# A change to a kernel

A Trainium2 kernel in raw Bass. Each change is traced through the code before it is run; then its result is given, and at the end why.

## The inputs

From the reference program:

~~~python
D_MODEL = 2048
BATCH = 1
SEQ = 256
DEPTH = 1
MEM_LEN = 256
N_BRANCH = 4
MIX_WIDTH = D_MODEL // 4
NSA_HEAD_DIM = 64
NSA_HEADS = MIX_WIDTH // NSA_HEAD_DIM
NSA_KV_GROUPS = 2
NSA_GQA = NSA_HEADS // NSA_KV_GROUPS
NSA_N_BRANCH = 3
NSA_CMP_LEN = 32
NSA_CMP_STRIDE = 16
NSA_SEL_BLOCK = 64
NSA_N_SEL = 16
NSA_WINDOW = 512
NSA_Q_BLOCK = 128
NSA_FORCE_SCORE = 1e6
HGRN_HEAD_DIM = 128
HGRN_HEADS = MIX_WIDTH // HGRN_HEAD_DIM
HGRN_CHUNK = 64
HGRN_F_MIN = 1e-6
POOL_WINDOWS = (2, 4, 8, 16)
POOL_GROUPS = 4
POOL_GROUP_DIM = MIX_WIDTH // POOL_GROUPS
SG_CHUNK = 128
SG_HEADS = 4
SG_HEAD_DIM = MIX_WIDTH // SG_HEADS
X_HEADS = 4
X_HEAD_DIM = 128
X_WIDTH = X_HEADS * X_HEAD_DIM
D_FF = 5632
CONV_WIDTH = 3
LN_EPS = 1e-5
NEG_INF = -1e30
DEEPNORM_ALPHA = (2 * DEPTH) ** 0.25
DEEPNORM_BETA = (8 * DEPTH) ** -0.25
W_IN_COLS = sum(IN_SPLITS)
N_MEM = 256
MLSTM_WIDTH = D_MODEL // 2
MLSTM_HEADS = 4
MLSTM_HEAD_DIM = MLSTM_WIDTH // MLSTM_HEADS
MLSTM_CHUNK = 64
def setup_inputs(seed=0):
    out = dict(first_inputs(seed))
    for name, value in second_inputs(seed + 1).items():
        if name != "x":
            out[name + "_2"] = value
    return out
def setup_inputs(seed=0):
    import zlib
    import numpy as np
    out = dict(_drawn_inputs(seed))
    spreads = {}
    factors = {'nsa_cmp_pos': 2.89,
     'hgrn_norm_g': 6.471,
     'pool_scale': 4.862,
     'sg_ln_g': 8.0,
     'sg_ln_b': 8.0,
     'sg_b': 5.568,
     'mem_ln_g': 8.0,
     'mem_ln_b': 7.231,
     'ffn_conv_b': 8.0,
     'conv_b_2': 8.0,
     'mh_g_2': 8.0,
     'rel_bias_2': 3.138}
    for name, (base, spread) in spreads.items():
        noise = np.random.default_rng([zlib.crc32(name.encode()), seed]).standard_normal(out[name].shape)
        drawn = base * np.exp(spread * noise) if base else spread * noise
        out[name] = jnp.asarray(drawn.astype(out[name].dtype))
    for name, factor in factors.items():
        out[name] = (out[name] * factor).astype(out[name].dtype)
    return out
~~~

## The kernel

This version passes the check below. Parts that the changes do not touch are left out, as marked.

~~~python
import itertools
from contextlib import ExitStack, contextmanager
import numpy as np
import concourse.bass as bass
from concourse import mybir
F32 = mybir.dt.float32
F32R = mybir.dt.float32r
ALU = mybir.AluOpType
ACT = mybir.ActivationFunctionType
AX = mybir.AxisListType.X
P = 128
T = 256
NT = T // P
# ... lines 14 to 57 left out
KV1_COLS, GATE_COLS, SPARSE_GATES = 280, 8, 24
KV1_BLOCK = [("F", 0, P, 0, 0), ("F", P, P, 0, T), ("F", 2 * P, SPARSE_GATES, 0, 2 * T)]
# ... lines 60 to 69 left out
ROW_TILES = 3
ROW_AT, ROW_N = {}, [0] * ROW_TILES
for _t, _name, _r in ROWS:
    ROW_AT[_name] = (_t, ROW_N[_t])
    ROW_N[_t] += _r
# ... lines 75 to 81 left out
    core = np.concatenate([ident, tri, ones], 1)
# ... lines 83 to 104 left out
    at, n = {}, 0
    for k, v in parts.items():
        at[k] = (n, n + v.shape[1])
# ... lines 108 to 112 left out
    def at(self, key, k=1):
        self.n[key] = self.n.get(key, 0) + k
        return self.n[key] + self.off.get(key, 0)
# ... lines 116 to 142 left out
def two_blocks(nc, a, tables, out):
    tab_at, _ = shape_tables()
    ctx = ExitStack()
    with ctx:
        def place(name, at, shape, dt=F32):
# ... lines 148 to 169 left out
        core = place("core", C0, [P, 3 * P])
        pcol = place("pcol", C0 + 3 * P * 4, [P, ROW_TILES, P])
        ident, tri, ones = (core[:, P * j:P * j + P] for j in range(3))
        prow = place("prow", Y1 + 26 * KB, [P, ROW_TILES, P])
# ... lines 174 to 187 left out
        n_gate = place("n_gate", Y1 + 24 * KB, [P, NT, 24])
# ... lines 189 to 192 left out
        n_gt = place("n_gt", Y1 + 16 * KB, [SPARSE_GATES, T])
# ... lines 194 to 278 left out
        ps = ctx.enter_context(nc.psum_tensor("ps", [P, 8 * 512], F32))
        PC = 2048
        PT_ = 3072
        PO = 3584
        TURN_AT = (PT_, PC)
        CROSS_TURN_AT = ((PT_, 0), (1024, 1536))
        FLIP_AT = (PT_, PO, PC)
# ... lines 286 to 299 left out
        block_saved = sem("block_saved")
# ... lines 301 to 308 left out
        operand = sem("operand")
        core_in = sem("core_in")
        params_in = sem("params_in")
        params_turned = sem("params_turned")
# ... lines 313 to 325 left out
        shifted = sem("shifted")
        mapped = sem("mapped")
# ... lines 328 to 369 left out
        OPERANDS = ["turn_params", "nsa", "xa0", "xa1", "gates2", "ml0", "ml1", "di0", "di1"]
# ... lines 371 to 379 left out
        def col(name, c=0, n=1):
            t, r = ROW_AT[name]
            return pcol[:, t, r + c:r + c + n]
# ... lines 383 to 429 left out
        behind_sparse = Shadow("hgrn", "merge", [*narrow_blocks(g_q), *narrow_blocks(g_k), ("T", g_v), ("T", g_g),
                                                 *narrow_blocks(p_c), ("T", s_u), ("T", s_v)] + [("T", None)] * (4 * NB))
        behind_lstm = Shadow("mlstm1", "out2", [*narrow_blocks(l_in[1][0]), *narrow_blocks(l_in[1][1]), ("T", l_in[1][2]), ("T", l_in[1][3]),
                                                *(b for d in d_in for b in (*narrow_blocks(d[0]), *narrow_blocks(d[1]), ("T", d[2])))])
        block = ctx.enter_context(nc.Block())
# ... lines 435 to 592 left out
        def _(act):
# ... lines 594 to 620 left out
            def mapping(*ins):
                act.wait_ge(shifted, w.at("shifted"))
                for n, (dst, src, fn) in enumerate(ins):
                    x = act.activation(dst, src, fn)
                    if n == len(ins) - 1:
                        x.then_inc(mapped, 1)
# ... lines 627 to 674 left out
            def fill(shadow, k):
                hi(min(at_unit[0] + SLOTS, shadow.end) - w.n["unit"])
                while shadow is behind_sparse and gates[0] < (at_unit[0] - BASE["gates"]) // CB:
                    save_gates()
                at_unit[0] = shadow.upto(at_unit[0], k)
# ... lines 680 to 716 left out
            mapping((n_gate[:, :, :], n_gate[:, :, :], ACT.Sigmoid))
            act.wait_ge(block_saved, 5)
# ... lines 719 to 1038 left out
        def _(pe):
# ... lines 1040 to 1131 left out
            def narrow_column(hi=act_h, first_of=None):
                for half in range(2):
                    b = w.at("block")
                    pe.wait_ge(block_saved, b - 2)
                    narrow_products(2, hi, ((w.n["block"] - 1) % 2) * 1024, first_of if half == 0 else None)
            def column(parts=F_BLOCK, units=4, hi=act_h, lo=act_l, first_of=None, chunk=0, last=True, turning=None):
# ... lines 1138 to 1140 left out
                elif w.n["block"] > 2:
                    pe.wait_ge(block_saved, b - 2)
                products(parts, units, hi, lo, ((w.n["block"] - 1) % 2) * 1024, first_of=first_of, chunk=chunk,
                         last=last, turning=turning)
            def gate_columns():
                b = w.at("block")
                pe.wait_ge(block_saved, b - 2)
# ... lines 1148 to 1155 left out
            def fill(shadow, k):
                for unit in range(w.n["unit"], shadow.upto(w.n["unit"], k)):
                    n, u = shadow.place(unit)
                    kind, place = shadow.blocks[n]
                    if u == 0:
                        b = w.at("block")
                        if b - 2 <= FIRST_GATE or shadow is not behind_sparse:
                            pe.wait_ge(block_saved, b - 2)
                        else:
                            pe.wait_ge(gate_done, b - 2 - FIRST_GATE)
                    bank = ((w.n["block"] - 1) % 2) * 1024
                    if kind == "N":
                        narrow_products(u + 1, act_h, bank, begin=u)
                    else:
                        products(T_BLOCK, u + 1, act_h, act_l, bank, begin=u, last=u == CB - 1)
            def saved():
                pe.wait_ge(block_saved, w.now("block"))
            def mm(o, left, right, start, stop):
                return pe.matmul(o, left, right, start=start, stop=stop, skip_group_check=True)
            def turn(o, src, n=P):
                k = src.shape[0]
                return pe.matmul(o, src, ident[0:k, 0:k], start=True, stop=True, is_transpose=True, skip_group_check=True)
            def flip(name, q, bank=None):
                src = mtok if name == "memory" else tok
                pe.wait_ge(normed, w.at("normed", NT))
                if bank is None:
                    bank = 2048 + (q % 2) * 1024
                    if q > 1:
                        pe.wait_ge(piece_ready, pieces(name, q - 1))
                for c in range(CB):
                    for h in range(NT):
                        x = turn(ps[:, bank + c * T + h * P:bank + c * T + h * P + P], src[:, q, h, c * P:c * P + P])
                x.then_inc(flipped, 1)
            def flip_tile(name, i):
                q, h = i % NB, i // NB
                bank = FLIP_AT[i % 3]
                pe.wait_ge(normed, w.at("normed"))
                if i >= 3:
                    pe.wait_ge(piece_ready, pieces(name, i - 2))
                for c in range(CB):
                    x = turn(ps[:, bank + c * P:bank + c * P + P], tok[:, q, h, c * P:c * P + P])
                x.then_inc(flipped, 1)
            def tile_unit(unit, h, hi, lo, bank, chunk, first, last):
                slot = (unit - 1) % SLOTS
                for k in range(CB):
                    for n, (wt, op) in enumerate(((whi, hi), (whi, lo), (wlo, hi))):
                        x = mm(ps[:, bank + h * UNIT:bank + h * UNIT + UNIT], op[:, chunk + k, h * P:h * P + P], wt[:, slot, k, :],
                               first and k + n == 0, last and k == CB - 1 and n == 2)
                return x
            EARLY = ((0,), (1,), (2,), (3,))
            def stay_warm(bank, n):
                for _ in range(n):
                    mm(ps[:, bank:bank + 3 * P], ident, core[:, :], True, True)
            def turn_probs(s, heads, keys, banks=TURN_AT):
                if w.n.get("turned", 0) and banks is TURN_AT:
                    pe.wait_ge(turned_saved, w.now("turned"))
                for kt in range(-(-keys // P)):
                    kn = min(keys, P)
                    w.at("turned")
                    for j in range(heads):
                        o = banks[kt] + j * P
                        x = turn(ps[0:kn, o:o + P], s[:, j, kt * P:kt * P + kn])
                    x.then_inc(turned, 1)
            def probs_kept():
                pe.wait_ge(turned_saved, w.now("turned"))
            def turn_rows(src, blocks, bank=PC):
                pe.wait_ge(left_ready, w.at("left"))
                for j, (o, n, c) in enumerate(blocks):
                    x = turn(ps[:, bank + o:bank + o + P], src[:, n, c * P:c * P + P])
                x.then_inc(result_ready, 1)
            def make_bias(n, bank):
                first, heads = BIAS_HEADS[n]
                pe.wait_ge(small_in, 16 * SMALL["bias"])
                for h in range(heads):
                    x = mm(ps[:, bank + h * 512:bank + h * 512 + SKEW], b_rel[:, first + h:first + h + 1].to_broadcast([REL, P]),
                           b_hot[:, :], True, True)
                x.then_inc(bias_made, 1)
            pe.wait_ge(core_in, 16)
            stay_warm(1024, 2)
            w.at("block")
            halved_products(0, act_h, act_l, "x")
            products(F_BLOCK, 4, act_h, act_l, 0, first_of="x", begin=IN_HALVES)
            column()
            column(KV1_BLOCK, turning=("memory", EARLY))
            narrow_column(alt_h, "memory")
            pe.wait_ge(block_saved, w.now("block") - 2)
            for h in range(NT):
                turn(ps[:, PO + h * SPARSE_GATES:PO + (h + 1) * SPARSE_GATES], n_gt[:, h * P:h * P + P])
            for v in range(2):
                for h in range(NT):
                    x = turn(ps[:, PT_ + v * T + h * P:PT_ + v * T + h * P + P], n_vt[:, v, h * P:h * P + P])
            x.then_inc(result_ready, 1)
            w.at("block")
            pe.wait_ge(params_in, 16 * len(ROWS))
# ... lines 1250 to 1256 stand in the diff
            halves = [slice(64 * g, 64 * g + 64) for g in range(2)]
# ... lines 1258 to 1263 stand in the diff
                           l == 0, l == 31)
            x.then_inc(result_ready, 1)
            fill(behind_sparse, 1)
            pe.wait_ge(left_ready, w.at("left"))
            for g in range(2):
                r = slice(64 * g, 64 * g + 64)
                for qt in range(NT):
                    for br in range(3):
                        n = NCMP if br == 0 else P * (qt + 1)
                        keys = n_kc[r, 0:NCMP] if br == 0 else n_kv[r, br + 1, 0:n]
                        for j in range(4):
                            x = mm(ps[:, PC + j * T:PC + j * T + n], n_q[r, j, qt * P:qt * P + P], keys, True, True)
                        x.then_inc(result_ready, 1)
                        fill(behind_sparse, 2)
                        pe.wait_ge(left_ready, w.at("left"))
                        turn_probs(n_s, 4, n)
                        fill(behind_sparse, 1)
                        probs_kept()
                        for j in range(4):
                            o = ps[64 * (j % 2):64 * (j % 2) + 64, PO + (j // 2) * P:PO + (j // 2) * P + P]
                            for kt in range(-(-n // P)):
                                kn = min(n, P)
                                v = n_vc[0:NCMP, g, :] if br == 0 else n_v[:, br - 1, kt, 64 * g:64 * g + 64]
                                x = mm(o, v, n_pt[0:kn, kt, j * P:j * P + P], br == 0 and j < 2, br == 2 and kt == qt)
                    x.then_inc(result_ready, 1)
            for l in range(-1, 7):
                fill(behind_sparse, 4 if l < 0 else 3)
                pe.wait_ge(left_ready, w.at("left"))
                for h in range(4):
                    for n in range(NT):
                        c = h * T + n * P
                        kk = g_k[:, h, n * P:n * P + P] if l < 0 else g_kh[:, c:c + P]
                        qq = g_q[:, h, n * P:n * P + P] if l < 0 else g_qh[:, c:c + P]
                        x = mm(ps[:, PC + c:PC + c + P], kk, qq, True, True)
                x.then_inc(result_ready, 1)
            fill(behind_sparse, 3)
            pe.wait_ge(left_ready, w.at("left"))
            for h in range(4):
                x = mm(ps[:, PC + h * P:PC + h * P + P], g_kh[:, h * T:h * T + P], g_qh[:, h * T + P:h * T + T], True, True)
            x.then_inc(result_ready, 1)
            fill(behind_sparse, 2)
            pe.wait_ge(left_ready, w.at("left"))
            for n in range(NT):
                for h in range(4):
                    o = ps[:, PC + n * 512 + h * P:PC + n * 512 + h * P + P]
                    x = mm(o, g_a[:, h, n, :], g_v[:, n, h * P:h * P + P], h == 0, n == 0)
                    if n:
                        x = mm(o, g_p[:, h * P:h * P + P], g_v[:, 0, h * P:h * P + P], False, True)
            x.then_inc(result_ready, 1)
            fill(behind_sparse, 3)
            turn_rows(g_t[:, :].rearrange("p (n c) -> p n c", n=NT), [(c * T + n * P, n, c) for c in range(4) for n in range(NT)])
            fill(behind_sparse, 4)
            pe.wait_ge(left_ready, w.at("left"))
            for g in range(4):
                x = mm(ps[:, PC + g * T:PC + g * T + T], p_w[:, g, :], p_b[:, g, :], g % 2 == 0, True)
            x.then_inc(result_ready, 1)
            fill(behind_sparse, 4)
            pe.wait_ge(left_ready, w.at("left"))
            for g in range(4):
                x = turn(ps[:, PC + g * P:PC + g * P + P], s_w[:, g, :])
            x.then_inc(result_ready, 1)
            fill(behind_sparse, 3)
            pe.wait_ge(left_ready, w.at("left"))
            for n in range(NT):
                for g in range(4):
                    o = n * 512 + g * P
                    x = mm(ps[:, PC + o:PC + o + P], s_wt[:, g, :], s_v[:, n, g * P:g * P + P], g == 0, True)
            x.then_inc(result_ready, 1)
            fill(behind_sparse, 4)
            turn_rows(s_o, [(c * T + n * P, n, c) for c in range(4) for n in range(NT)])
            while w.n["unit"] < behind_sparse.end:
                fill(behind_sparse, 4)
            pe.wait_ge(piece_ready, pieces("branches"))
            for n in range(4):
                for cb in range(NB):
                    if n == 3 and cb > 1:
                        flip("mixed", cb - 2)
                    column(T_BLOCK, units=1, hi=alt_h, lo=alt_l, chunk=n * CB)
            flip("mixed", 2)
            def last_column(name, hi, lo):
# ... lines 1344 to 1503 left out
            answers = (PO, 512)
# ... lines 1505 to 1528 left out
            pe.wait_ge(block_saved, b - 2)
# ... lines 1530 to 1537 left out
            for h in range(NT):
                for c in range(3):
                    if h == 0:
                        pe.wait_ge(lo_done, first + c)
                        b = w.at("block")
                        if c < 2:
                            pe.wait_ge(block_saved, b - 2)
# ... lines 1545 to 1561 left out
            pe.wait_ge(block_saved, w.now("block") - 1)
# ... lines 1563 to 1571 left out
            for g in range(2):
# ... lines 1573 to 1578 left out
                for qt in range(NT):
# ... lines 1580 to 1595 left out
                    for j in range(2):
                        for kt in range(qt + 1):
                            x = mm(ps[:, PO + j * T:PO + j * T + T], l_pt[:, kt, j * P:j * P + P],
# ... lines 1599 to 1602 left out
            for g in range(2):
# ... lines 1604 to 1607 left out
                for qt in range(NT):
# ... lines 1609 to 1629 left out
                    for j in range(4):
                        for kt in range(qt + 1):
                            x = mm(ps[:, PO + j * P:PO + j * P + P], v[:, kt, j * P:j * P + P],
# ... lines 1633 to 1644 left out
            for head in range(4):
                b = w.at("block")
                pe.wait_ge(block_saved, b - 2)
# ... lines 1648 to 1652 left out
                pe.wait_ge(block_saved, b - 1)
# ... lines 1654 to 1701 left out
        def _(dve):
# ... lines 1703 to 1729 left out
            def lo_to(unit):
                lo(max(0, unit - w.n.get("rounded", 0)))
            def link(ins):
                ins.then_inc(dve_step, 1)
                dve.wait_ge(dve_step, w.at("step"))
            def tell(name, ins):
                told[0] += 1
                assert after(name) == told[0], name
                ins.then_inc(operand, 1)
                dve.wait_ge(operand, told[0])
            ahead = [0]
            def to_act(ins):
                ins.then_inc(shifted, 1)
                lo_to(ahead[0])
                dve.wait_ge(mapped, w.at("mapped"))
            def before(unit):
                lo_to(unit + SLOTS - 1)
                ahead[0] = unit + SLOTS
# ... lines 1748 to 1752 left out
            def copy(dst, src):
                return dve.tensor_copy(dst, src)
            def tt(dst, x, y, op):
                return dve.tensor_tensor(dst, x, y, op)
            def split(hi, low, src, name=None, piece=False):
                link(copy(hi, src))
# ... lines 1759 to 1762 left out
                elif name:
                    tell(name, x)
# ... lines 1765 to 1776 left out
            def kept(ins):
                ins.then_inc(block_saved, 1)
                dve.wait_ge(block_saved, w.now("block"))
# ... lines 1780 to 1794 left out
            def catch_up(shadow):
                while stored[0] < shadow.complete(at_unit[0]) and shadow.blocks[stored[0]][1] is not None:
# ... lines 1797 to 1799 left out
                    else:
                        kept(copy(dst[:, :, :], two(arrived(4))))
                    stored[0] += 1
            def fill(shadow, k):
                lo_to(at_unit[0])
                catch_up(shadow)
                ahead[0] = min(at_unit[0] + SLOTS, shadow.end)
                lo_to(ahead[0] - 1)
                at_unit[0] = shadow.upto(at_unit[0], k)
            def softmax(s, heads, n, gate=None, floor=False, weight=None, src=None):
# ... lines 1810 to 1814 left out
                to_act(tt(s, src, wide(m, n), ALU.subtract))
# ... lines 1816 to 1847 left out
            def deviation():
                for h in range(NT):
                    link(dve.bn_aggr(mv[:, h, :], bst[:, h, :]))
                to_act(dve.tensor_scalar(rstd[:, :], mv[:, :, 1], EPS, None, ALU.add))
# ... lines 1852 to 1877 left out
            def tile_deviation(h):
                link(dve.bn_aggr(mv[:, h, :], bst[:, h, :]))
                to_act(dve.tensor_scalar(rstd[:, h:h + 1], mv[:, h, 1:2], EPS, None, ALU.add))
                link(dve.reciprocal(rstd[:, h:h + 1], rstd[:, h:h + 1]))
            def tile_normal(name, h, which):
                for q in which:
                    c, x = slice(q * UNIT, (q + 1) * UNIT), tok[:, q, h, :]
                    dve.scalar_tensor_tensor(x, x, mv[:, h, 0:1], gain_t[name][:, c], ALU.subtract, ALU.mult).then_inc(dve_step, 1)
                    w.at("step")
                for n, q in enumerate(which):
                    c, x = slice(q * UNIT, (q + 1) * UNIT), tok[:, q, h, :]
                    dve.wait_ge(dve_step, w.now("step") - len(which) + 1 + n)
                    dve.scalar_tensor_tensor(x, x, rstd[:, h:h + 1], bias_t[name][:, c], ALU.mult, ALU.add).then_inc(normed, 1)
            def tile_low(name, hi, dst, i):
                q, h = i % NB, i // NB
                bank = FLIP_AT[i % 3]
                c, t = slice(CB * q, CB * q + CB), slice(h * P, h * P + P)
                dve.wait_ge(high_ready, w.at("high"))
                tt(dst[:, c, t], four(ps[:, bank:bank + UNIT]), hi[:, c, t].bitcast(F32), ALU.subtract).then_inc(piece_ready, 1)
                assert w.at("piece") == pieces(name, i + 1)
            def second_tile(name, unit):
                ahead[0] = 0
                tile_deviation(1)
                tile_low(name, act_h, act_l, 2)
                tile_normal(name, 1, (0, 1))
                tile_low(name, act_h, act_l, 3)
                tile_low(name, act_h, act_l, 4)
                lo_to(unit)
                lo_to(unit + 1)
                tile_low(name, act_h, act_l, 5)
                tile_normal(name, 1, (2,))
                lo_to(unit + 2)
                tile_low(name, act_h, act_l, 6)
                tile_normal(name, 1, (3,))
                lo_to(unit + 3)
                tile_low(name, act_h, act_l, 7)
            low_of("x", act_h, act_l, res, 0)
            lo_first()
            for q in range(1, NB):
                low_of("x", act_h, act_l, res, q)
                lo_first() if q < IN_HALVES else lo_by_pairs(1)
            for q in range(NB):
                lo_to(5 + q)
                if q == 2:
                    kept(dve.tensor_scalar(n_q[:, :, :], four(arrived(4)), 0.125, None, ALU.mult))
                dve.wait_ge(memory_in[q], 16)
                statistics(mtok, q)
            deviation()
            dve.wait_ge(gains_in, gains_loaded("memory"))
            normal("memory", mtok, 0, normed)
            lo_to(9)
            normal("memory", mtok, 1, normed)
            lo_to(10)
            normal("memory", mtok, 2, normed)
            low("memory", alt_h, alt_l, 0)
            lo_to(11)
            normal("memory", mtok, 3, normed)
            low("memory", alt_h, alt_l, 1)
            x = arrived(4)
            link(copy(n_kv[:, 0:3, :], x[:, 0:768].rearrange("p (s t) -> p s t", s=3)))
            kept(copy(n_vt[:, 0, :], x[:, 768:1024]))
            lo_to(12)
            low("memory", alt_h, alt_l, 2)
            lo_to(13)
            low("memory", alt_h, alt_l, 3)
            lo_to(15)
            x = arrived(4)
            link(copy(n_kv[:, 3, :], x[:, 0:256]))
            link(copy(n_vt[:, 1, :], x[:, 256:512]))
            kept(copy(n_gt[:, :], x[0:SPARSE_GATES, 512:768]))
            lo_to(18)
            key_halves = scaled_keys(m_k, 128 ** -0.5)
            next(key_halves)
            dve.wait_ge(pos_in, 32)
            for kv in range(2):
                for half in range(2):
                    src = n_kv[:, kv, 16 * half:16 * half + 240].rearrange("p (c l) -> p l c", l=16)
                    x = tt(n_win[:, kv, 16 * half:16 * half + 16, :], src,
                           n_pos[:, kv, 16 * half:16 * half + 16].unsqueeze(2).to_broadcast([P, 16, NCMP]), ALU.add)
                    to_pe(x) if kv + half == 2 else link(x)
            lo_to(19)
            for _ in key_halves:
# ... lines 1960 to 1973 stand in the diff
            from_pe()
            for g in range(2):
                link(copy(n_kc[64 * g:64 * g + 64, 0:NCMP], ps[64 * g:64 * g + 64, PC + 512 * g:PC + 512 * g + NCMP]))
            to_pe(copy(n_vc[0:NCMP, :, :], ps[0:NCMP, PT_:PT_ + 1024].rearrange("p (g e) -> p g e", g=2)[:, :, 0:64]))
            dve.wait_ge(keys_out, 16)
            dve.wait_ge(memory_low_out, 16)
            dve.wait_ge(small_in, 16 * SMALL["nsa"])
            for g in range(2):
                for qt in range(NT):
                    for br in range(3):
                        n = NCMP if br == 0 else P * (qt + 1)
                        dist = n_tab[:, 2 * P + 16 * qt:2 * P + 16 * qt + n] if br == 0 else n_tab[:, 2 * P - n:2 * P]
                        fill(behind_sparse, 3)
                        from_pe()
                        for j in range(4):
                            slope = 2.0 ** -(4 * g + j + 1)
                            link(dve.scalar_tensor_tensor(n_s[:, j, 0:n], dist, -slope, ps[:, PC + j * T:PC + j * T + n],
                                                          ALU.mult, ALU.add))
                        o = 12 * g + br
                        softmax(n_s[:, :, 0:n], 4, n, gate=n_gate[:, qt, o:o + 10:3], floor=br == 0)
                    from_pe()
                    o = two(ps[:, PO:PO + 256])
                    x = copy(mixed_in[:, 2 * g:2 * g + 2, qt * P:qt * P + P], o)
                    tell("nsa", x) if g + qt == 2 else link(x)
            catch_up(behind_sparse)
            assert stored[0] == FIRST_GATE - 6
            lb, e = col("lb", 0, 4), st[:, 0:4]
            to_act(tt(e, lb, lb, ALU.subtract))
            link(dve.reciprocal(st[:, 4:8], e))
            link(tt(e, e, st[:, 4:8], ALU.mult))
            link(tt(st[:, 8:12], e, e, ALU.subtract))
            link(dve.tensor_scalar(st[:, 12:16], st[:, 8:12], -1.0, 1.0, ALU.mult, ALU.add))
            fill(behind_sparse, 4)
            to_act(copy(g_k[:, :, :], g_k[:, :, :]))
            for h in range(4):
                link(dve.tensor_scalar(g_k[:, h, :], g_k[:, h, :], st[:, 12 + h:13 + h], st[:, 8 + h:9 + h],
                                       ALU.mult, ALU.add))
            to_act(dve.tensor_scalar(g_k[:, :, :], g_k[:, :, :], 1e-6, None, ALU.max))
            link(dve.tensor_scalar(g_k[:, :, :], g_k[:, :, :], -1.0, 1.0, ALU.mult, ALU.add))
            link(copy(g_qh[:, :], g_q[:, :, :].rearrange("p h t -> p (h t)")))
            lo_to(at_unit[0] + 1)
            to_pe(copy(g_kh[:, :], g_k[:, :, :].rearrange("p h t -> p (h t)")))
            q = g_q[:, :, :].rearrange("p h t -> p (h t)")
            k = g_k[:, :, :].rearrange("p h t -> p (h t)")
            acc = g_a[:, :, :, :].rearrange("p h n t -> p (h n) t")
            blocks8 = ps[:, PC:PC + 1024].rearrange("p (b t) -> p b t", b=8)
            dve.wait_ge(small_in, 16 * SMALL["hgrn"])
            from_pe()
            link(tt(acc, blocks8, over(ident, 8), ALU.mult))
            for l in range(8):
                h = 1 << l
                def halves(x):
                    return x.rearrange("p (m two h) -> p m two h", two=2, h=h)
                pv, ev = halves(g_p[:, :]), halves(g_t[:, :])
                last = pv[:, :, 0, h - 1:h].to_broadcast([P, 512 // h, h])
                fill(behind_sparse, 3)
                to_act(tt(ev[:, :, 0, :], last, pv[:, :, 0, :], ALU.subtract))
                link(tt(halves(g_qh[:, :])[:, :, 1, :], halves(q)[:, :, 1, :], ev[:, :, 1, :], ALU.mult))
                to_pe(tt(halves(g_kh[:, :])[:, :, 0, :], halves(k)[:, :, 0, :], ev[:, :, 0, :], ALU.mult))
                if l < 7:
                    link(tt(pv[:, :, 1, :], pv[:, :, 1, :], last, ALU.add))
                    from_pe()
                    t8 = g_t[:, :].rearrange("p (b t) -> p b t", b=8)
                    link(tt(t8, blocks8, over(g_mask[:, l, :], 8), ALU.mult))
                    link(tt(acc, acc, t8, ALU.add))
                else:
                    from_pe()
                    to_pe(copy(g_p[:, 0:512], ps[:, PC:PC + 512]))
            fill(behind_sparse, 2)
            fill(behind_sparse, 3)
            from_pe()
            x8 = g_t[:, :].rearrange("p (b t) -> p b t", b=8)
            to_act(copy(st[:, 16:17], st[:, 12:13]))
            link(dve.tensor_reduce(st[:, 0:8], x8, AX, ALU.add))
            to_act(dve.tensor_scalar(st[:, 0:8], st[:, 0:8], 1.0 / P, EPS, ALU.mult, ALU.add))
            link(dve.reciprocal(st[:, 0:8], st[:, 0:8]))
            link(tt(x8, blocks8, wide(st[:, 0:8], P), ALU.mult))
            o2 = two(g_t[:, :])
            to_act(tt(o2, o2, over(g_norm[:, :], NT), ALU.mult))
            to_pe(tt(o2, o2, g_g[:, :, :], ALU.mult))
# ... lines 2054 to 2058 left out
            for g in range(4):
# ... lines 2060 to 2062 left out
                link(copy(dst[:, g:4, 0:h], src[:, g:4, 0:h]))
                src = dst
            link(copy(p_b[:, 0, :], p_a[:, 0, :]))
            link(copy(p_b[:, 2, :], p_a[:, 2, :]))
# ... lines 2067 to 2075 left out
            to_act(copy(st[:, 16:17], s_v[:, 0, 0:1]))
            to_act(copy(st[:, 16:17], s_v[:, 0, 0:1]))
# ... lines 2078 to 2080 left out
            to_act(dve.tensor_scalar(st[:, 32:34], st[:, 41:44:2], EPS, None, ALU.add))
# ... lines 2082 to 2103 left out
            dve.sem_inc(block_saved, 4 * NB)
            w.at("block", 4 * NB)
            w.at("unit", BASE["merge"] - BASE["gates"])
            for n in range(4):
                for cb in range(NB):
# ... lines 2109 to 2115 left out
                    dve.sem_inc(gate_used, 1)
# ... lines 2117 to 2158 left out
            def block0_taps():
# ... lines 2160 to 2168 left out
                dve.sem_inc(conv_done, 1)
# ... lines 2170 to 2188 left out
            def ffn(layer):
                ring = BASE[IN[layer]]
                assert w.n["rounded"] == ring + 4
                dve.sem_inc(silu_used, 1)
# ... lines 2193 to 2212 left out
                dve.sem_inc(block0_hidden, 1)
# ... lines 2214 to 2277 left out
            ahead[0] = 0
# ... lines 2279 to 2300 left out
            def below_top(t):
                tt(x_s[t][:, :, :], scores[t], wide(top[t], T), ALU.subtract).then_inc(shifted, 1)
            def shares(t):
                dve.wait_ge(mapped, w.at("mapped"))
# ... lines 2305 to 2317 left out
            copy(x_v[:, 0, :], ps[:, PC:PC + UNIT]).then_inc(values_kept, 1)
            dve.wait_ge(unit_done, w.at("unit", 4))
            copy(x_v[:, 1, :], ps[:, PC + UNIT:PC + 2 * UNIT]).then_inc(values_kept, 1)
            for qt in range(NT):
                from_pe()
                o = (PO, 512)[qt]
# ... lines 2324 to 2333 left out
            ahead[0] = 0
# ... lines 2335 to 2341 left out
            dve.sem_inc(conv_done, 1)
# ... lines 2343 to 2361 left out
            ahead[0] = BASE["gates2"] + 3
            norm("x3", tok, act_h, act_l, (0, 0, 0, BASE["gates2"] + 4))
            def gates():
# ... lines 2365 to 2370 left out
                to_act(tt(l_e[:, :, :], l_e[:, :, :], f, ALU.min))
                to_act(dve.tensor_scalar(l_e[:, :, :], l_e[:, :, :], 1.0, None, ALU.add))
                link(dve.tensor_scalar(l_lf[:, :, :], f, 0.0, None, ALU.min))
                to_pe(tt(l_lf[:, :, :], l_lf[:, :, :], l_e[:, :, :], ALU.subtract))
            def sums():
                from_pe()
                link(copy(l_cum[:, :, :], ps[:, PC:PC + 8].rearrange("p (n h) -> p n h", n=2)))
                tell("gates2", tt(l_i[:, :, :], l_gate[:, :, 0:4], l_cum[:, :, :], ALU.subtract))
            for n, dst in enumerate(l_in[0]):
                before(w.now("unit") + 4)
                kept(copy(dst[:, :, :], (four if dst.shape[1] == 4 else two)(arrived(4))))
                if n == 0:
                    kept(copy(l_gt[:, :], arrived(1)[0:GATE_COLS, 0:T]))
# ... lines 2384 to 2389 left out
            def convolved(g, part):
# ... lines 2391 to 2397 left out
                for j, s in ((2, 1), (1, 2), (0, 3)):
                    for c in range(4):
                        y = dve.scalar_tensor_tensor(l_a[:, c, s:T], x[:, c, 0:T - s], tap(j, c), l_a[:, c, s:T],
                                                     ALU.mult, ALU.add)
                        if j == 0 and c == 3:
                            to_act(y)
# ... lines 2404 to 2406 left out
            for g in range(2):
# ... lines 2408 to 2412 left out
                ahead[0] = at_unit[0] + 1
                to_pe(dve.tensor_scalar(k[:, :, :], k[:, :, :], 1.0 / 16, None, ALU.mult))
                to_act(copy(st[:, 16:17], ident[:, 0:1]))
                for qt in range(NT):
# ... lines 2417 to 2427 left out
                    to_act(tt(l_s[:, :, 0:n], l_s[:, :, 0:n], wide(m, n), ALU.subtract))
# ... lines 2429 to 2438 left out
                    link(copy(l_h[:, :], ps[:, PO:PO + 512]))
# ... lines 2440 to 2442 left out
                    to_act(dve.tensor_scalar(st[:, 32:34], st[:, 41:44:2], EPS, None, ALU.add))
# ... lines 2444 to 2450 left out
                    if qt:
                        lo_to(at_unit[0] + 2)
                        if g == 0:
                            ahead[0] = 0
# ... lines 2455 to 2458 left out
                    x = copy(mixed_in[:, 4 * g:4 * g + 4, qt * P:qt * P + P], four(ps[:, PT_:PT_ + 512]))
                    tell(f"ml{g}", x) if qt else link(x)
# ... lines 2461 to 2473 left out
            for g in range(2):
# ... lines 2475 to 2480 left out
                for qt in range(NT):
# ... lines 2482 to 2486 left out
                    else:
                        ahead[0] = 0
# ... lines 2489 to 2505 left out
                    o = four(ps[:, PO:PO + 512])
# ... lines 2507 to 2509 left out
                    else:
                        x = copy(mixed_in[:, 8:12, qt * P:qt * P + P], o)
                        tell("di0", x) if qt else link(x)
# ... lines 2513 to 2522 left out
            ahead[0] = 0
# ... lines 2524 to 2531 left out
            def values_queries(pieces_ready=0):
                lo_to(w.now("unit") + 4 + 3)
                kept(copy(x_v[:, :, :], two(arrived(4))))
# ... lines 2535 to 2544 left out
            for head in range(4):
# ... lines 2546 to 2552 left out
                if head < 3:
                    link(copy(x2_o[:, 4 * head:4 * head + 4, :], four(ps[:, PC:PC + 1024])))
# ... lines 2555 to 2562 left out
            ahead[0] = 0
# ... lines 2564 to 2576 left out
            ahead[0] = 0
            for h in range(NT):
# ... lines 2579 to 2587 left out
                to_act(dve.tensor_scalar(rstd[:, h:h + 1], mv[:, h, 1:2], EPS, None, ALU.add))
# ... lines 2589 to 2632 left out
~~~

## The check

Each version is built for the chip and then run in the instruction-level simulator with its race detector on. The run must end, and the outputs must be finite and agree with the reference within bounds. A version can fail by a data race, a semaphore race, a deadlock, NaN or inf, wrong values, a read of memory that it has not written, or a refusal by the build. The simulator fills memory that was never written with NaN and refuses most reads of bytes that still belong to an earlier tile.

## Change 1, to the kernel above

~~~diff
--- before.py
+++ after.py
@@ -1250,7 +1250,7 @@
             for t in range(ROW_TILES):
                 x = turn(ps[:, PC + t * P:PC + t * P + ROW_N[t]], prow[0:ROW_N[t], t, :])
             x.then_inc(params_turned, 1)
-            fill(behind_sparse, 2)
+            fill(behind_sparse, 1)
             pe.wait_ge(operand, after("turn_params"))
             pe.wait_ge(small_in, 16 * SMALL["nsa"])
             pe.wait_ge(left_ready, w.at("left"))
@@ -1258,6 +1258,7 @@
             for l in range(32):
                 for g, r in enumerate(halves):
                     mm(ps[r, PC + 512 * g:PC + 512 * g + NCMP], n_w[r, 0, l, :], n_win[r, 0, l, :], l == 0, l == 31)
+            fill(behind_sparse, 1)
             for l in range(32):
                 for g, r in enumerate(halves):
                     x = mm(ps[0:NCMP, PT_ + 512 * g:PT_ + 512 * g + 64], n_win[r, 1, l, :], n_w[r, 1, l, :],
@@ -1960,14 +1961,15 @@
                 pass
             from_pe()
             link(copy(n_v[:, :, :, :].rearrange("p v n e -> p (v n e)"), ps[:, PT_:PT_ + 2 * T]))
-            ahead[0] = 20
-            to_act(copy(n_gate[:, :, :].rearrange("p n c -> p (n c)"), ps[:, PO:PO + NT * SPARSE_GATES]))
-            dve.sem_inc(block_saved, 1)
-            w.at("block")
+            copy(n_gate[:, :, :].rearrange("p n c -> p (n c)"), ps[:, PO:PO + NT * SPARSE_GATES]).then_inc(shifted, 1)
             dve.wait_ge(params_turned, 1)
             for t in range(ROW_TILES):
                 x = copy(pcol[:, t, 0:ROW_N[t]], ps[:, PC + t * P:PC + t * P + ROW_N[t]])
                 tell("turn_params", x) if t == ROW_TILES - 1 else link(x)
+            lo_to(20)
+            dve.wait_ge(mapped, w.at("mapped"))
+            dve.sem_inc(block_saved, 1)
+            w.at("block")
             fill(behind_sparse, 2)
             dve.wait_ge(memory_high_out, 16 * NB)
             fill(behind_sparse, 1)
~~~

### Trace

1. The diff, hunk by hunk.
 - PE: `fill(behind_sparse, 2)` after the `params_turned` increment becomes 1.
 - PE: a new `fill(behind_sparse, 1)` stands between the 32-step key group (`PC + 512*g`, banks 4 and 5) and the 32-step value group (`PT_ + 512*g`, banks 6 and 7).
 - DVE: the n_gate copy from `PO` now increments `shifted` directly. The `mapped` wait, `sem_inc(block_saved, 1)` and `w.at("block")` move below the pcol copies, with `lo_to(20)` in place of `ahead[0] = 20`.

2. PE units. Does the total stay the same? Two units before `x.then_inc(result_ready, 1)` become 1 + 1, so `upto` ends at the same place if it advances k units. The blocks after KV1 are narrow_column's two, then the extra `w.at("block")` for the turned gates, then the shadow. Each shadow block starts at u == 0 with `b = w.at("block")` and, for the blocks here, `pe.wait_ge(block_saved, b - 2)`; later units of that block take no new block wait.

3. Block numbers. On PE: first block 1, `column()` 2, KV1 3, narrow_column 4 and 5, gate turn 6. The first shadow block is 7, so its wait is `block_saved >= 5`. On DVE or ACT the saves are those of blocks 1 to 5, and the moved `sem_inc` is number 6. The shadow's first block therefore needs only five saves and does not depend on the moved increment. ACT's `act.wait_ge(block_saved, 5)` after its mapping agrees with that number.

4. Bank of block 7: `((7 - 1) % 2) * 1024` = 0, banks 0 and 1 (up to 1023, banks 0-1). Block 8 uses 1024, banks 2 and 3, and waits for 6. The inserted unit writes banks 0 and 1 only, while the key group holds banks 4 and 5 and the value group starts in 6 and 7. No zero region is shared; the key group is already stopped at l == 31.

5. Is there a cycle around the first fill? PE's first unit needs rounded weights, from ACT (hi) and DVE (lo). PE then waits `operand >= after("turn_params")`, which DVE sends after the pcol copies. In the earlier order DVE passed `to_act` first, whose `lo_to(ahead[0])` = `lo_to(20)` rounded before turn_params. Now `lo_to(20)` follows `tell`. PE's fill of one unit before the operand wait needs one unit's low part.

6. Which unit is that? halved_products plus products take block 1's 4 units, column 4, KV1 4, narrow_column 2 blocks of 2 each: `narrow_products(2, ...)`. That gives 4 + 4 + 4 + 4 = 16 units. DVE's own waits agree: `lo_to(15)`, with `arrived(4)` closing KV1, `lo_to(18)` before the keys and `lo_to(19)` before their second half. So the first shadow unit is 17, the second 18. Both lie under 19, rounded by `lo_to(19)`, printed before `from_pe()`. Neither fill needs the moved `lo_to(20)`.

7. Can DVE's `lo_to(20)` stall? It needs ACT's hi for unit 20, whose slot reuse depends on PE progress; the SLOTS value is in left-out lines. ACT at that point reaches `mapping`, waiting `shifted`. The increment comes before the pcol copies, as in the earlier order. If slots number 4, unit 20 needs unit 16 done, already past. The earlier version did this same rounding while PE could have gone through units 17 and 18; PE now has 17 before the operand and 18 after it, with turn_params sent ahead of `lo_to(20)`. PE's 18 needs no later DVE work, so no loop forms.

8. The copy without a `link`. n_gate is next touched by ACT after `shifted`; `mapped` is awaited before later gate reads in softmax. The source at `PO` (bank 7): does the PE overwrite it early? The value group writes `PT_ + 512` = 3584 = `PO` for g = 1, bank 7, n_vt's turn region being bank 6. Earlier, PE reached that group only after `operand >= after("turn_params")` and `left_ready`. The DVE read of PO completed before turn_params, since `to_act` waited through `mapped`. Now only program order places the n_gate copy ahead.

9. Is that order real? `tell` increments on the last pcol copy; the preceding pcol copies are linked, each waiting on its own `dve_step`. DVE is strict FIFO per the Trainium skill's PSUM page, and its Vector page says the next op does not start until the pipe empties, though it warns this is not a data-visibility fence for read-after-write. The n_gate copy's PSUM reads finish before the later copies finish; the fence warning concerns its SBUF write, which ACT orders through `shifted`. PE's hazard is a write after that read. Still, a detector that counts only semaphores would need in-order completion on DVE.

10. Does the kernel already rely on this? `below_top` and `tile_normal` use unlinked increments, and `copy(x_v[:, 0, :], ...)` similarly. In `second_tile`, order is carried by explicit waits. In-order completion on one queue supports the read being covered by the later increment.

11. The `left_ready` wait on PE: `to_pe(x)` at kv + half == 2, printed before, is unchanged.

12. `sem_inc(block_saved, 1)` moved: could other increments race? Saves 1 to 5 precede; DVE's `kept` waits follow in `fill`'s catch_up, after the `sem_inc`. ACT's wait for 5 is met before 6; PE waits 6 at block 8. `w.at("mapped")` is called once, in order.

13. Riskiest is the `PO` read against the value group's write to bank 7, closed by PE's `pe.wait_ge(operand, after("turn_params"))` with DVE's ordered queue. Cycles close by `lo_to(19)`. Passing is forecast, with residual risk on the unlinked copy and unseen slot count.

Verdict before the run: it passes the check (chance of passing: 77 in 100).

### Result

The version passed the check. It also gave the right result on a Trainium2 chip.

## Why change 1 passed

A near version failed with a data race:

~~~text
PsumBankConflict: PSUM bank conflict (core 0): PE WRITE(ps) and the earlier DVE READ(ps) both use PSUM bank 7, partitions 0-31, and nothing orders them: the earlier instruction is DVE instruction #82 and engine PE is only synchronized with DVE instructions through #81.
Prior Instruction I-20076 : DVE TensorCopy wait:S[operand]>=1 out=[dt.float32@n_gate_83_set:[[48, 128], [1, 48]]] in=[dt.float32@ps_set+3584:[[4096, 128], [1, 48]]]  update:S[shifted]++1
[cut]
~~~

From that version to this one:

~~~diff
--- before.py
+++ after.py
@@ -1962,10 +1962,11 @@
             from_pe()
             link(copy(n_v[:, :, :, :].rearrange("p v n e -> p (v n e)"), ps[:, PT_:PT_ + 2 * T]))
+            copy(n_gate[:, :, :].rearrange("p n c -> p (n c)"), ps[:, PO:PO + NT * SPARSE_GATES]).then_inc(shifted, 1)
             dve.wait_ge(params_turned, 1)
             for t in range(ROW_TILES):
                 x = copy(pcol[:, t, 0:ROW_N[t]], ps[:, PC + t * P:PC + t * P + ROW_N[t]])
                 tell("turn_params", x) if t == ROW_TILES - 1 else link(x)
-            ahead[0] = 20
-            to_act(copy(n_gate[:, :, :].rearrange("p n c -> p (n c)"), ps[:, PO:PO + NT * SPARSE_GATES]))
+            lo_to(20)
+            dve.wait_ge(mapped, w.at("mapped"))
             dve.sem_inc(block_saved, 1)
             w.at("block")
~~~

The easiest place to break is bank 7. PE turns `n_gt` into `PO` = 3584, DVE copies that to `n_gate`, and PE then writes the same words again: the value group at `PT_ + 512 * g` with g = 1 also starts at 3584. PE waits in between on `pe.wait_ge(operand, after("turn_params"))`.

In the near version the `n_gate` copy followed `tell("turn_params", x)`. The message shows that copy as DVE #82, carrying `wait:S[operand]>=1`, and says PE is synchronized only through #81, likely the last `pcol` copy. Nothing ordered PE's write after the read, so bank 7 conflicted.

Here the copy precedes the `pcol` copies, so the increment of `operand` stands after it in DVE order and covers it. The rule comes from the message, which counts the DVE instructions PE is synchronized through, together with the PSUM page's strict FIFO for VectorE. In the kernel before the change `to_act` also preceded `tell` and waited on `mapped`.

The new fill is safe: it continues block 7, which the shortened fill opened after waiting for `block_saved >= 5` and which writes from word 0, not banks 4 to 7. Its low parts precede `from_pe()` through `lo_to(19)`. The moved `sem_inc` is the sixth save, needed first by block 8.

The trace in hindsight. The decisive step is 8, with 9: it names `PO` against the value group and sees that only DVE program order covers the read. 

Step 9 leaves out half of its page: after "does not start until the pipe empties" the Vector page adds that a next op that is not held starts earlier, so strict FIFO carries the claim. Step 10 leans on similar code elsewhere, which proves nothing about this pair.

Step 7 guesses "If slots number 4", since `SLOTS` is not printed. The counts in steps 3 and 6 depend partly on left-out bodies of `column` and `scaled_keys`. The pass settles the doubts on bank 7 and on a stall at `lo_to(20)` for this build, and the chip run gave the right result.

To carry over. When a linked PSUM read is made asynchronous or moved, find the next PE write to that bank and check that the semaphore PE waits on covers the read, as one incremented by a compute instruction at or after the read in DVE order does.
